# A change to a kernel

A Trainium2 kernel in raw Bass. Each change is traced through the code before it is run; then its result is given, and at the end why.

## The inputs

From the reference program:

~~~python
D_MODEL = 2048
BATCH = 1
SEQ = 256
DEPTH = 1
GRID_W = 64
CTX_LEN = 256
D_MIX = D_MODEL
D_ATTN = D_MIX // 2
D_RWKV = D_MIX - D_ATTN
HEAD_DIM = 64
N_HEADS_A = D_ATTN // HEAD_DIM
N_KV_HEADS = 4
GQA_GROUP = N_HEADS_A // N_KV_HEADS
WINDOW = 128
BLOCK = 128
BAND = BLOCK + 2 * WINDOW
ROPE_BASE = 10000.0
RWKV_HEAD = 64
N_HEADS_R = D_RWKV // RWKV_HEAD
D_DECAY_LORA = max(32, int(round(1.8 * D_RWKV ** 0.5 / 32)) * 32)
D_AAA_LORA = max(32, int(round(1.8 * D_RWKV ** 0.5 / 32)) * 32)
D_GATE_LORA = max(32, int(round(0.6 * D_RWKV ** 0.8 / 32)) * 32)
D_FF = -(-(8 * D_MODEL) // (3 * 256)) * 256
NORM_EPS = 1e-6
LNX_EPS = 64e-5
MASK_VALUE = -1e30
ATTN_SPLITS = (D_ATTN, N_KV_HEADS * HEAD_DIM, N_KV_HEADS * HEAD_DIM)
RWKV_SPLITS = (D_RWKV, D_RWKV, D_RWKV, D_DECAY_LORA, D_DECAY_LORA, D_AAA_LORA, D_AAA_LORA, D_GATE_LORA)
D_IN_ATTN = sum(ATTN_SPLITS)
D_IN_RWKV = sum(RWKV_SPLITS)
D_IN = D_IN_ATTN + D_IN_RWKV
F32 = jnp.float32
DEPTH_2 = 2
def setup_inputs(seed=0):
    out = dict(first_inputs(seed))
    for name, value in second_inputs(seed + 1).items():
        if name != "x":
            out[name + "_2"] = value
    return out
def setup_inputs(seed=0):
    import zlib
    import numpy as np
    out = dict(_drawn_inputs(seed))
    spreads = {}
    factors = {'attn_sink': 8.0,
     'k_a': 4.019,
     'lnx_g': 7.203,
     'lnx_b': 8.0,
     'norm_b_2': 8.0,
     'mem_norm_g_2': 8.0,
     'kv_norm_g_2': 8.0,
     'final_norm_g_2': 2.727}
    for name, (base, spread) in spreads.items():
        noise = np.random.default_rng([zlib.crc32(name.encode()), seed]).standard_normal(out[name].shape)
        drawn = base * np.exp(spread * noise) if base else spread * noise
        out[name] = jnp.asarray(drawn.astype(out[name].dtype))
    for name, factor in factors.items():
        out[name] = (out[name] * factor).astype(out[name].dtype)
    return out
~~~

## The kernel

This version passes the check below. Parts that the changes do not touch are left out, as marked.

~~~python
import itertools
from collections import Counter
from contextlib import ExitStack
import numpy as np
import concourse.bass as bass
from concourse import mybir
F32 = mybir.dt.float32
F32R = mybir.dt.float32r
ALU = mybir.AluOpType
ACT = mybir.ActivationFunctionType
AX = mybir.AxisListType
MUL, ADD, SUB, MAX = ALU.mult, ALU.add, ALU.subtract, ALU.max
# ... lines 13 to 18 left out
SEMAPHORES = (
# ... lines 20 to 31 left out
    + ["pre_mm", "pre_s", "pre_v", "pre_g", "inv_mm", "inv_v", "inv_s", "ld_inv", "zero_v", "xbd_s", "xbd_g", "adv_mm", "adv_s", "adv_v"]
# ... lines 33 to 55 left out
def weight_stream():
# ... lines 57 to 59 left out
    for i, w in enumerate((f"mem{lay}", n, kg) for lay in range(2) for n in range(8) for kg in range(4)):
# ... lines 61 to 73 left out
    for k0, k1 in ((0, 4), (4, 8), (8, 11)):
        if k0 == 0:
            in_turns("ffn1", 0, "ffn3", 0)
        for j in range(max(1, 2 * k0), 2 * k1):
            for i, w in enumerate((name, j, kg) for name in ("ffn1", "ffn3") for kg in range(4)):
# ... lines 79 to 101 left out
    for j, (name, nt, kg) in enumerate(names):
# ... lines 103 to 109 left out
EARLY_LOADS = {GATE + i: (at, free) for i, (at, free) in enumerate((
    (2, ("pre_mm", (7, "v"))), (3, ("pre_v", (7, "bh"))), (4, ("inv_mm", (7, 5, 1, "Xt"))), (5, ("inv_mm", (7, 5, 1, "T1"))),
    (0, ("adv_mm", (7, "U"))), (1, ("adv_mm", (5, "Z")))))}
EARLY_SPLITS = {GATE + i: free for i, free in enumerate((
# ... lines 114 to 171 left out
class Program:
    own_sem = None
    end_sem = None
    def __init__(self, mem, io, out, sems, table, e=None):
        self.A, self.io, self.out, self.sems, self.table = mem.__getitem__, io, out, sems, table
# ... lines 177 to 179 left out
        self.ps = self.A("ps")
        self.names()
    def sig(self, name, key, by=1):
        self.count[name] += by
        if self.live:
            assert self.table[name, key] == self.count[name], (name, key)
        else:
            assert (name, key) not in self.table, (name, key)
            self.table[name, key] = self.count[name]
        return self.sems[name]
# ... lines 190 to 196 left out
    def own(self):
# ... lines 198 to 212 left out
    def X(self, b):
        return self.ps[:, 4 + b, :]
    def G(self, b):
        return self.ps[:, b, :]
    def pair(self, b):
        return self.ps[:, b:b + 2, :].rearrange("p b n -> p (b n)")
# ... lines 219 to 221 left out
    def names(self):
        A = self.A
# ... lines 224 to 259 left out
        for n in ("lw", "t", "u", "Pinv"):
# ... lines 261 to 265 left out
        for p in range(2):
            q = {n: A(n + str(p)).rearrange("p (x c n) -> p x c n", x=2, c=8) for n in
                 ("ar", "AKA", "Xt", "X", "BT")}
# ... lines 269 to 288 left out
    def schedule(self):
# ... lines 290 to 308 left out
        both = [(fb, 0, "B", 128 * fb, "both", 0) for fb in range(2)]
# ... lines 310 to 337 left out
        for n, g in enumerate(outs):
# ... lines 339 to 342 left out
        for part, (k0, k1) in enumerate(((0, 4), (4, 8), (8, 11))):
# ... lines 344 to 376 left out
        before = None
# ... lines 378 to 433 left out
        at = T * (R % 2) if R >= 10 else 0
# ... lines 435 to 445 left out
    def gemm(self, name, nt, kgs, outs, frees, ev, w=256, kbase=0, norm=None):
# ... lines 447 to 451 left out
        for b, at in enumerate(job.banks):
# ... lines 453 to 455 left out
        for at, kg in enumerate(kgs):
# ... lines 457 to 473 left out
    def low(self, job):
        return self.ps[:, job.banks[0]:job.banks[0] + 2, T:2 * T]
    def high(self, job):
        return self.ps[:, job.banks[0]:job.banks[0] + 2, 0:T]
# ... lines 478 to 520 left out
    def tokens(self, n, first=0):
        f, b = (64 * (ck - first) for ck in self.chunks(n))
        return slice(f, f + 64), slice(b + 63, b - 1 if b else None, -1)
# ... lines 524 to 591 left out
    def inv_bank(self, s):
        return self.ps[:, 5 + 2 * s, :]
    def t_bank(self, s):
        return self.ps[:, 4 + 2 * s, 0:256]
    def x_bank(self, s):
        return self.ps[:, 4 + 2 * s, 256:512]
    def own_half(self, n, lv, s, d):
        X = self.A(f"X{n % 2}")[HALF[d], 512 * s:512 * s + 512].rearrange("p (c m) -> p c m", c=8)
        own = self.XD[HALF[d], s, :, 32 * d:32 * d + 32].rearrange("p c (b n) -> p c b n", n=2 ** lv)
        return own, self.even(X, lv)
# ... lines 602 to 664 left out
    def then_rotate(self, g):
        for i, _ in enumerate(g):
# ... lines 667 to 698 left out
        for tiles, after in groups:
# ... lines 700 to 723 left out
        before = None
        for tiles, after in groups:
# ... lines 726 to 802 left out
    def with_split(self, g, k):
        self.used_before = dict(self.used)
        for i, _ in enumerate(g):
# ... lines 806 to 812 left out
    def with_last_mix(self, name, heads):
        steps = 10 if name == "w_out_b" else 6
        for i, _ in enumerate(heads):
# ... lines 816 to 830 left out
SL = [slice(64 * c, 64 * c + 64) for c in range(8)]
HALF = (slice(0, 64), slice(64, 128))
class Tensor(Program):
# ... lines 834 to 891 left out
    def products(self, t, job, outs, w, kg, begun, final):
# ... lines 893 to 897 left out
        for kc in range(4):
            for n, (bi, off, kind, c0, acts, tb) in enumerate(outs):
# ... lines 900 to 912 left out
                if kind[0] == "W":
# ... lines 914 to 917 left out
                    else:
                        r = slice(128 * tb, 128 * tb + 128)
# ... lines 920 to 927 left out
                else:
                    o = self.G(job.banks[bi])[:, off:off + w]
                    r = slice(128 * tb, 128 * tb + 128)
                    pairs = [(o, ah[:, r], hi[:, kc, :]), (o, ah[:, r], lo[:, kc, :]), (o, al[:, r], hi[:, kc, :])]
                for m, (o, x, y) in enumerate(pairs):
# ... lines 933 to 951 left out
    def attn(self):
        def scores(j):
            c, qb = divmod(j, 2)
            for half, r in enumerate(HALF):
# ... lines 956 to 959 left out
            for half, r in enumerate(HALF):
# ... lines 961 to 969 left out
        def products(j):
# ... lines 971 to 976 left out
            for k in range(4):
                for half, r in enumerate(HALF):
# ... lines 979 to 1001 left out
        o = self.G(2)[:, 0:64].rearrange("p (b c h) -> p b c h", b=4, c=8)
        yield
        for c in range(8):
            self.wait_ge("kk_s", ("sq", c))
            for b in range(4):
                m = self.e.matmul(o[:, b, c, :], squares[:, c % 2, 128 * b:128 * b + 128], self.blk[:, ::64], start=True, stop=True)
            m.then_inc(self.sig("kk_mm", c), 1)
            yield
        yield from range(2)
    def key_scales(self):
        squares = self.A("sq")
        for c in range(8):
            self.bank(2 + c % 2, "kk_v", ("kk", c))
            self.wait_ge("kk_s", ("wide", c))
            for b in range(4):
                m = self.e.transpose(self.G(2 + c % 2)[:, 128 * b:128 * b + 128], squares[:, c % 4, 128 * b:128 * b + 128], self.ident)
            m.then_inc(self.sig("kk_mm", ("in", c)), 1)
            yield
    def bonus_a(self, c, k):
        aup = self.A("aup")
        self.bank(k, "out_s", (c, "th"))
        self.bank(k + 1, "out_s", (c, "th"))
        for d, h in enumerate(HALF):
            m = self.e.matmul(self.ps[:, k + d, 0:256], aup[h, 128 * c:128 * c + 128], self.wdad[h, 1, 256:512],
                              start=True, stop=True, skip_group_check=True)
        m.then_inc(self.sig("out_mm", (c, "a")), 1)
    def bonus_v(self, c, k):
        gup, gup2 = self.A("gup"), self.A("gup2")
        self.bank(k, "out_v", (c, "gated"))
        self.bank(k + 1, "out_v", (c, "bonus"))
        o = self.ps[:, k, 0:256]
        self.wait_ge("ld_gup", 1)
        self.wait_ge("ev_v", (("w_gd", 0, 0), ("g", 1)))
        self.e.matmul(o, gup[:, 128 * c:128 * c + 128], self.gd[:, 0, :], start=True, stop=False)
        self.e.matmul(o, gup2[96:128, 128 * c:128 * c + 128], self.gd[96:128, 1, :], start=False, stop=True).then_inc(self.sig("out_mm", (c, "gate")), 1)
        self.wait_ge("out_v", (c, "rk3"))
        self.e.matmul(self.ps[:, k + 1, 0:256], self.blk, self.rk[:, c % 4, :], start=True, stop=True).then_inc(self.sig("out_mm", (c, "rk")), 1)
    def two_banks(self, k, name, key):
        self.bank(k, name, key)
        self.bank(k + 1, name, key)
        return self.ps[:, k:k + 2, :].rearrange("p x (c n) -> p x c n", c=8)
    def pre_lw(self, n, k):
        wup, wd = self.A("wup"), self.A("lora")[:, 0, 64 * n:64 * n + 64]
        self.wait_ge("kk_s", "lora")
        self.wait_ge("ld_rwkv", 3)
        self.two_banks(k, "pre_v", (n, "lw1"))
        for j in range(2):
            for h in HALF:
                m = self.e.matmul(self.ps[h, k + j, :], wd[h, :], wup[h, 512 * j:512 * j + 512], start=True, stop=True)
        m.then_inc(self.sig("pre_mm", (n, "lw")), 1)
    def pre_ab(self, n, k):
        aup, ad = self.A("aup"), self.own_blocks(n // 4)[:, 128 * (n % 4):128 * (n % 4) + 128]
        self.two_banks(k, "pre_v", (n, "ab1"))
        self.by_blocks(k, aup, ad, (n, "ab"))
# ... lines 1056 to 1062 stand in the diff
        self.wait_ge("pre_s", (n, "lw"))
        self.by_blocks(k, self.A("lw"), self.rwc[:, 384:512], (n, "L"))
    def by_feature(self, o, lhs, rhs, name, key):
        for c in range(8):
            for s, r in enumerate(HALF):
                for d, h in enumerate(HALF):
                    m = self.e.matmul(o[h, s, c, :], lhs(r, s, d, c), rhs(r, s, d, c), start=True, stop=True)
        m.then_inc(self.sig(name, key), 1)
    def turned(self, k, src, key):
        for c in range(8):
            at = 128 * (c % 4)
            m = self.e.transpose(self.ps[:, k + c // 4, at:at + 128], src[:, 128 * c:128 * c + 128], self.ident)
        m.then_inc(self.sig("pre_mm", key), 1)
    def pre_v(self, n, k):
        for c in range(4):
            self.wait_ge("ev_v", (("w_v", c, 0), 1))
        self.wait_ge("pre_s", (n, "vb"))
        self.two_banks(k, "pre_s", (n, "vt"))
        self.turned(k, self.A("lw"), (n, "v"))
    def pre_k(self, n, k):
        self.two_banks(k, "pre_s", (n, "kt"))
        self.wait_ge("pre_v", (n, "kh"))
        self.turned(k, self.A("t"), (n, "k"))
    def pre_b(self, n, k):
        self.two_banks(k, "pre_s", (n, "btok"))
        self.wait_ge("pre_v", (n, "bh"))
        self.turned(k, self.A("u"), (n, "b"))
    def pre_bt(self, n, k):
        bh, ar = self.joint["u"], self.sets[n % 2]["ar"]
        o = self.two_banks(k, "pre_v", (n, "BT"))
        self.wait_ge("pre_v", (n, "ar1"))
# ... lines 1094 to 1101 stand in the diff
        self.by_feature(o, lambda r, s, d, c: kh[r, d, c, :], lambda r, s, d, c: ar[r, d, c, :], "pre_mm", (n, "ak"))
    def both_ar(self, n, r, d, c):
        a, b = sorted((AR_AT[n % 2] + 64 * (8 * d + c), ARR_AT + 512 * c + 128 * (n % 2) + 64 * d))
        return self.A("all")[r, a:2 * b - a].rearrange("p (x m) -> p x m", x=2)[:, :, 0:64]
    def two_products(self, n, half, k, lhs, key):
        o = self.ps[:, k:k + 2, :].rearrange("p s (c m) -> p s c m", c=4)
        for c in range(4 * half, 4 * half + 4):
            for s, r in enumerate(HALF):
                for d, h in enumerate(HALF):
                    m = self.e.matmul(o[h, s, c % 4, :], lhs[r, d, c, :], self.both_ar(n, r, d, c), start=True, stop=True)
        m.then_inc(self.sig("pre_mm", key), 1)
    def pre_bt2(self, n, half, k):
        self.two_banks(k, "pre_v", (n, f"bt2{half}"))
        self.wait_ge("pre_v", (n, "ar1"))
        self.wait_ge("pre_v", (n, "arr1"))
        self.two_products(n, half, k, self.joint["u"], (n, f"bt2{half}"))
    def pre_ak2(self, n, half, k):
        self.two_banks(k, "pre_v", (n, f"ak2{half}"))
        self.two_products(n, half, k, self.joint["t"], (n, f"ak2{half}"))
    def inv_t1(self, n, lv, s):
        q, o = self.sets[n % 2], self.t_bank(s).rearrange("p (a m) -> p a m", a=4)
        self.wait_ge("xbd_s", (n, lv, s))
        self.wait_ge("xbd_g", (n, lv, s))
        if lv == 1:
            self.wait_ge("pre_v", (n, "BT" if n < 4 else "bt21"))
        for c in range(8):
            m = self.e.matmul(o[HALF[c % 2], c // 2, :], q["BT"][:, s, c, :], self.XD[:, s, c, :], start=True, stop=True)
        m.then_inc(self.sig("inv_mm", (n, lv, s, "T1")), 1)
    def inv_x(self, n, lv, s):
        q, o = self.sets[n % 2], self.x_bank(s).rearrange("p (a m) -> p a m", a=4)
        self.wait_ge("inv_s", (n, lv - 1, s))
        self.wait_ge("inv_v", (n, lv, s, "T1"))
        for c in range(8):
            m = self.e.matmul(o[HALF[c % 2], c // 2, :], q["Xt"][:, s, c, :], self.T1[:, s, c, :], start=True, stop=True)
        m.then_inc(self.sig("inv_mm", (n, lv, s, "x")), 1)
    def inv_xt(self, n, lv, s):
        X, o = self.A(f"X{n % 2}")[:, 512 * s:512 * s + 512], self.inv_bank(s)
        if lv:
            self.wait_ge("inv_v", (n, lv, s, "x"))
        else:
            self.wait_ge("pre_v", (n, "X"))
            self.wait_ge("pre_s", (n, "X"))
            if n:
                self.wait_ge("inv_s", (n - 1, 5, s))
        for a in range(4):
            m = self.e.transpose(o[:, 128 * a:128 * a + 128], X[:, 128 * a:128 * a + 128], self.ident)
        m.then_inc(self.sig("inv_mm", (n, lv, s, "Xt")), 1)
    def adv_av(self, n, k):
        q = self.sets[n % 2]
        if n == 7:
            for s in range(2):
                self.wait_ge("inv_s", (7, 5, s))
        self.r_out = o = self.two_banks(k, "adv_s", (n, "R"))
        self.wait_ge("pre_v", (n, "AKA" if n < 4 else "ak21"))
        self.wait_ge("pre_s", (n, "vt"))
        for s in range(2):
            for c in range(8):
                for d, h in enumerate(HALF):
                    m = self.e.matmul(o[HALF[c % 2], d, 4 * s + c // 2, :], q["AKA"][h, s, c, :], q["vtok"][h, c, s, :],
# ... lines 1161 to 1163 left out
    def adv_r(self, n, k):
        q, Z, o = self.sets[n % 2], self.joint["Z"], self.r_out
        if n:
            self.wait_ge("adv_v", (n - 1, "z"))
            for crossed in range(2):
                for c in range(8):
                    for s, r in enumerate(HALF):
                        d = s ^ crossed
                        m = self.e.matmul(o[HALF[c % 2], d, 4 * s + c // 2, :], q["ar"][r, d, c, :], Z[r, d, c, :],
# ... lines 1173 to 1178 left out
    def adv_u(self, n, k):
        q, R = self.sets[n % 2], self.joint["R"]
        o = self.two_banks(k, "adv_s", (n, "U"))
# ... lines 1182 to 1184 left out
        for s in range(2):
            for a in range(4):
                for t, r in enumerate(HALF):
                    for d, h in enumerate(HALF):
                        m = self.e.matmul(o[h, t, 4 * s + a, :], q["Xt"][r, s, 2 * a + d, :], R[r, d, 4 * s + a, :], start=True, stop=True)
        m.then_inc(self.sig("adv_mm", (n, "U")), 1)
    def by_token(self, o, lhs, rhs, first, last):
        for c in range(8):
            for d, h in enumerate(HALF):
                for s, r in enumerate(HALF):
                    m = self.e.matmul(o[r, d, c, :], lhs(h, s, c), rhs(h, s, c), start=first and c == 0, stop=last, skip_group_check=True)
# ... lines 1196 to 1204 left out
    def adv_z(self, n, k):
        o = self.two_banks(k, "adv_v", (n, "z1" if n else "z"))
        self.wait_ge("pre_s", (n, "kt"))
        self.by_token(o, self.tokens_of(n, "ktok"), self.tokens_of(n, "vtok"), True, False)
        self.wait_ge("pre_s", (n, "btok"))
        self.wait_ge("adv_s", (n, "U"))
        self.by_token(o, self.tokens_of(n, "btok"), self.solved, False, True).then_inc(self.sig("adv_mm", (n, "Z")), 1)
    def adv_yz(self, n, k):
        q, Z = self.sets[n % 2], self.joint["Z"]
        self.y_out = o = self.two_banks(k, "adv_s" if n < 6 else "adv_v", (n, "y"))
        for c in range(8):
            for d in range(2):
                for r in HALF:
# ... lines 1218 to 1225 left out
    def out_mean(self, p):
# ... lines 1227 to 1238 left out
        for j in range(4):
            at = slice(128 * j, 128 * j + 128)
# ... lines 1241 to 1346 left out
    def dil_head(self, ms, c, h, last):
        at = lambda m: self.ring[m % len(self.ring)]
# ... lines 1349 to 1353 left out
        for qb in range(2):
# ... lines 1355 to 1357 left out
            b = self.pair(6) if qb else self.X(1 - ob)
# ... lines 1359 to 1381 left out
class Scalar(Program):
    own_sem, end_sem = "own_s", "end_s"
    def act(self, out, in_, func, **kw):
        return self.e.activation(out, in_, func, **kw)
    def begin(self):
        self.wait_ge("ld_const", 0)
        self.act(self.tm[0][:, 0:32], self.cst("c", 32), ACT.Tanh, scale=0.5).then_inc(self.sig("silu_s", 0), 1)
# ... lines 1389 to 1411 left out
        bank, group = (self.X(2), 3) if r < 3 else (self.X(0), 7)
# ... lines 1413 to 1416 left out
    def rooted(self, out, in_, scale, i):
        return self.act(out, in_, ACT.Sqrt, scale=scale, bias=self.cst("eps", 2)[:, i:i + 1])
# ... lines 1419 to 1434 left out
    def silu(self, again, half):
        at = slice(1024 * half, 1024 * half + 1024)
        self.wait_ge("ld_c2" if again else "ld_c", 0)
        self.act(self.silu_half[again][:, at], self.silu_in[:, at], ACT.Tanh, scale=0.5).then_inc(self.sig("silu_s", ("rows", again, half)), 1)
# ... lines 1439 to 1459 left out
    def ev_shift2(self, job, dst, c, f):
        self.wait_ge("mm", job.n)
        self.wait_ge("gain_v", "ts")
        for fb in range(2):
            self.act(dst[:, c + fb, :], self.G(job.banks[fb]), ACT.Copy,
                     scale=self.ts_rem[:, f + fb:f + fb + 1]).then_inc(self.sig("own_part", (job.key, fb)), 1)
    def rope_raw(self, R, bank, off, w, scale, key):
        if R >= 4:
            self.wait_ge("rope_v", (R - 4, "add"))
        self.act(self.tm[R % 4], self.G(bank)[:, off:off + w], ACT.Copy, scale=scale).then_inc(self.sig("ev_s", key), 1)
# ... lines 1470 to 1485 left out
    def ev_r(self, job, n):
        self.wait_ge("mm", job.n)
        self.wait_fence(self.hb_free)
        for fb in range(2):
            f = 2 * n + fb
            self.act(self.rT[:, f, :], self.G(job.banks[0])[:, 256 * fb:256 * fb + 256], ACT.Copy,
                     scale=self.ts_rem[:, f:f + 1]).then_inc(self.sig("own_part", (job.key, fb)), 1)
    def ev_gd(self, job):
        self.wait_ge("mm", job.n)
        self.wait_ge("ada_end", BY_PE[-1])
        for fb in range(2):
            self.act(self.gd[:, fb, :], self.G(job.banks[0])[:, 256 * fb:256 * fb + 256], ACT.Copy,
                     scale=self.ts_rem[:, 26 + fb:27 + fb]).then_inc(self.sig("own_part", (job.key, fb)), 1)
    def gd_gates(self):
        key = ("w_gd", 0, 0)
        for fb in range(2):
            self.wait_ge("ev_v", (key, fb - 1))
            self.act(self.gd[:, fb, :], self.gd[:, fb, :], ACT.Tanh, scale=0.5).then_inc(self.sig("own_part", (key, "t", fb)), 1)
    def attn(self):
        def context(j):
# ... lines 1506 to 1510 left out
            self.act(self.pbuf[j % 2][:, :, 256:512], self.ps[:, 4:6, 256:512], ACT.Copy).then_inc(self.sig("at_s", (j, "c")), 1)
        def soft(j):
            c, p, k = j // 2, self.pbuf[j % 2], 8 * (j % 8)
            self.wait_ge("at_v", (j, "nm"))
            for half in range(2):
                self.act(p[:, half, :], p[:, half, :], ACT.Exp, bias=self.cols[:, k + 2 + half:k + 3 + half],
# ... lines 1517 to 1519 left out
            self.act(es, es, ACT.Exp).then_inc(self.sig("at_s", (j, "es")), 1)
# ... lines 1521 to 1548 left out
    def rwkv_lora(self):
        self.wait_ge("ev_v", (("w_wa", 0, 0), 1))
        self.wait_ge("mod_v", LATE - 1)
        f, b = (self.wdad[h].rearrange("p l (o n) -> p l o n", o=2) for h in HALF)
        to_f, to_b = (self.A("lora")[h].rearrange("p l (o n) -> p l o n", o=2) for h in HALF)
# ... lines 1554 to 1558 left out
        for i in range(2):
            a, to = self.wdad[:, 1, 256 * i:256 * i + 256], self.own_blocks(i).rearrange("p (k x n) -> p x k n", k=4, x=2)
            for x in range(2):
                v = (a[:, ::-1] if x else a).rearrange("p (k n) -> p k n", k=4)
                self.act(to[:, x], v, ACT.Copy, scale=self.blk[:, 64 * x:64 * x + 1]).then_inc(
# ... lines 1564 to 1567 left out
    def key_norms(self):
        self.wait_fence(self.hb_free)
        for c in range(8):
            if c >= 2:
                self.wait_ge("kk_mm", c - 2)
            self.act(self.A("sq2")[:, c % 2, :], self.kT[:, c, :], ACT.Square, scale=self.cst("k_k", 8)[:, c:c + 1]).then_inc(self.sig("kk_s", ("sq", c)), 1)
            yield
        yield
        inverse = self.A("inv")
        flat = inverse.rearrange("p b c h -> p (b c h)")
        self.wait_ge("kk_v", "max")
        self.act(flat, flat, ACT.Sqrt).then_inc(self.sig("kk_s", "rt"), 1)
        yield
        for c in range(4):
            self.key_scale(c)
        yield
    def key_scales(self):
        for c in range(8):
            if 2 <= c < 6:
                self.wait_ge("kk_mm", ("in", c - 2))
                self.key_scale(c + 2)
            yield
    def key_scale(self, c):
        self.wait_ge("kk_v", "rc")
        self.act(self.A("sq")[:, c % 4, :].rearrange("p (b h n) -> p b h n", b=4, h=2),
                 self.A("inv")[:, :, c, :].unsqueeze(3).to_broadcast([128, 4, 2, 64]), ACT.Copy).then_inc(self.sig("kk_s", ("wide", c)), 1)
    def bonus_begin(self):
        self.wait_ge("pre_mm", self.last_pre(7))
        self.e.dma_start(self.A("gup"), self.io["g_up"][0:128, :]).then_inc(self.sig("ld_gup", 0, 16), 16)
        self.e.dma_start(self.A("gup2")[96:128, :], self.io["g_up"][128:160, :]).then_inc(self.sig("ld_gup", 1, 16), 16)
        self.wait_ge("pre_mm", (7, "ab"))
        self.wait_ge("pre_v", (7, "arr1"))
        self.wait_ge("inv_mm", (6, 5, 1, "T1"))
    def bonus_a(self, c, k):
        self.wait_ge("out_mm", (c, "a"))
        if c >= 2:
            self.wait_ge("out_v", (c - 2, "rk0"))
        for d in range(2):
            at = 32 + 8 * d + c
            self.act(self.th[:, c % 2, d, :], self.ps[:, k + d, 0:256], ACT.Tanh, bias=self.cols[:, at:at + 1],
                     scale=0.5).then_inc(self.sig("out_s", (c, "th" if d else "th0")), 1)
    def bonus_k(self, c):
        rk = self.rk[:, c % 4, :]
        self.wait_ge("out_v", (c, "rk0"))
        self.act(rk, rk, ACT.Identity, scale=self.cols[:, 16 + c:17 + c], bias=self.cols[:, 24 + c:25 + c]).then_inc(self.sig("out_s", (c, "rk1")), 1)
    def bonus_v(self, c, k):
        self.wait_ge("out_mm", (c, "gate"))
        self.act(self.A(f"gate{c // 4}")[:, c % 4, :], self.ps[:, k, 0:256], ACT.Copy, scale=self.cst("lnx_g", 8)[:, c:c + 1]).then_inc(self.sig("out_s", (c, "gate")), 1)
    def wait_done(self, n):
        if n < 2:
            self.wait_ge("at_mm", (15, "o"))
        else:
            self.wait_ge("adv_mm", self.last_adv(n - 2))
    def pre_lw(self, n, k):
        lw = self.A("lw")
        self.wait_ge("pre_v", (n, "lw1"))
        self.act(lw, lw, ACT.Tanh, scale=0.5).then_inc(self.sig("pre_s", (n, "lw0")), 1)
        self.wait_ge("pre_s", (n, "lw0"))
        self.act(lw, lw, ACT.Identity, scale=-0.5 * DECAY, bias=self.A("hk")[:, 16:17]).then_inc(self.sig("pre_s", (n, "lw")), 1)
    def pre_ab(self, n, k):
        t = self.A("t")
        self.wait_ge("pre_v", (n, "ab1"))
        self.act(t, t, ACT.Tanh, scale=0.5).then_inc(self.sig("pre_s", (n, "t")), 1)
    def pre_decay(self, n, k):
        L = self.ps[:, k:k + 2, :].rearrange("p b (c x n) -> p (b c) x n", c=4, x=2)
        self.wait_ge("pre_mm", (n, "L"))
        if n:
            self.wait_ge("pre_v", (n - 1, "bh"))
        else:
            self.wait_ge("mm", TILES[GATE - 5].n)
        self.act(self.A("Pinv"), self.pair(k), ACT.Exp, scale=-1.0).then_inc(self.sig("pre_s", (n, "Pinv")), 1)
        if n:
            self.wait_ge("pre_v", (n - 1, "arr1" if n > 4 else "pc"))
        self.act(self.PP.rearrange("p x c n -> p c x n")[:, :, :, 1:65], L, ACT.Exp).then_inc(self.sig("pre_s", (n, "PP")), 1)
        v = self.joint["lw"]
        self.act(v[:, 0], self.vT[:, :, 64 * n:64 * n + 64], ACT.Copy).then_inc(self.sig("pre_s", (n, "vf")), 1)
        self.act(v[:, 1], self.vT[:, :, self.tokens(n)[1]], ACT.Copy).then_inc(self.sig("pre_s", (n, "vb")), 1)
    def pre_v(self, n, k):
        self.wait_ge("pre_mm", (n, "v"))
        self.wait_done(n)
        self.act(self.A(f"vtok{n % 2}"), self.pair(k), ACT.Copy).then_inc(self.sig("pre_s", (n, "vt")), 1)
    def pre_k(self, n, k):
        self.wait_ge("pre_mm", (n, "k"))
        self.act(self.A(f"ktok{n % 2}"), self.pair(k), ACT.Copy).then_inc(self.sig("pre_s", (n, "kt")), 1)
    def pre_x(self, n, k):
        if n >= 2:
            self.wait_ge("inv_mm", (n - 2, 5, 1, "Xt"))
        elif n == 0:
            self.wait_ge("mm", TILES[GATE - 1].n)
        self.act(fc16(self.A(f"X{n % 2}"))[:, :, 1::2], self.rwc[:, 224:256].unsqueeze(1).to_broadcast([128, 16, 32]),
                 ACT.Copy).then_inc(self.sig("pre_s", (n, "X")), 1)
    def pre_b(self, n, k):
        self.wait_ge("pre_mm", (n, "b"))
        self.act(self.A(f"btok{n % 2}"), self.pair(k), ACT.Copy).then_inc(self.sig("pre_s", (n, "btok")), 1)
    def inv_xt(self, n, lv, s):
        Xt = self.A(f"Xt{n % 2}")[:, 512 * s:512 * s + 512]
        if lv < 5:
            if lv:
                self.wait_ge("inv_v", (n, lv, s, "x"))
            else:
                self.wait_ge("pre_v", (n, "X"))
                self.wait_ge("pre_s", (n, "X"))
                if n:
                    self.wait_ge("inv_mm", (n - 1, 5, s, "T1"))
                else:
                    self.wait_ge("zero_v", 1)
            self.act(*self.own_half(n, lv + 1, s, 1), ACT.Copy).then_inc(self.sig("xbd_s", (n, lv + 1, s)), 1)
        self.wait_ge("inv_mm", (n, lv, s, "Xt"))
        if lv == 0:
            self.wait_done(n)
        self.act(Xt, self.inv_bank(s), ACT.Copy).then_inc(self.sig("inv_s", (n, lv, s)), 1)
    def adv_r(self, n, k):
        self.wait_ge("adv_mm", (n, "R"))
        if n:
            self.wait_ge("adv_mm", (n - 1, "U"))
        self.act(self.A("R"), self.pair(k), ACT.Copy).then_inc(self.sig("adv_s", (n, "R")), 1)
    def adv_u(self, n, k):
        self.wait_ge("adv_mm", (n, "U"))
        if n:
            self.wait_ge("adv_mm", self.last_adv(n - 1))
        self.act(self.A("U"), self.pair(k), ACT.Copy).then_inc(self.sig("adv_s", (n, "U")), 1)
    def adv_y(self, n, k):
        if n < 6:
            self.wait_ge("adv_mm", (n, "Y"))
            for d, tx in enumerate(self.tokens(n, 4)):
                self.act(self.yT[:, :, tx], fc(self.ps[:, k + d, :]), ACT.Copy).then_inc(self.sig("adv_s", (n, "y" if d else "y0")), 1)
    def out_mean(self, p):
# ... lines 1695 to 1730 left out
    def ev_x(self, job, n, gate, r):
# ... lines 1732 to 1736 left out
        if r == 4:
# ... lines 1738 to 1740 left out
            for c in (2 * n, 2 * n + 1):
                self.act(self.acts["HA"][0][:, c, :], self.xt[:, c, :], ACT.Copy, scale=self.gs[:, 16 + c:17 + c]).then_inc(self.sig("n_hi", (4, c)), 1)
        self.act(self.work4[4 + n % 3][:, 0:2, :], self.xt[:, 2 * n:2 * n + 2, :], ACT.Square).then_inc(self.sig("sq_s", (r, n)), 1)
        if r == 4:
            for c in range(2):
                at = 2 * n + c
                self.act(self.work4[4 + n % 3][:, 2 + c, :], self.xt[:, at, :], ACT.Square,
                         scale=self.cst("final1", 16)[:, at:at + 1]).then_inc(self.sig("sq_s", (5, n) if c else (5, n, 0)), 1)
# ... lines 1749 to 1753 left out
    def glu_gate(self, job, j):
# ... lines 1755 to 1760 left out
        self.act(s[:, 0:2, :], s[:, 2:4, :], ACT.Tanh, scale=0.5).then_inc(self.sig("glu_s", (j, "th")), 1)
# ... lines 1762 to 1781 left out
        at = 8 * lay + n
# ... lines 1783 to 1785 left out
    def finish_on(self, kind, job, m):
        dst = self.ring[m % len(self.ring)]
        self.wait_ge("mm", job.n)
        if kind[:3] != "rot":
            self.ring_free(m)
            self.act(dst, self.low(job), ACT.Copy).then_inc(self.sig("ev_s", (job.key, "low")), 1)
            if kind == "gated":
                self.wait_ge("ev_v", (job.key, "r" if job.key[0] == "w_in_a" else 0))
                self.act(dst, self.gate_sum, ACT.Tanh, scale=0.5).then_inc(self.sig("ev_s", (job.key, "th")), 1)
        else:
            for c in range(2):
# ... lines 1797 to 1799 left out
                self.act(self.tm[R % 4], self.G(job.banks[c])[:, T:2 * T], ACT.Copy, scale=ROT_SCALE[kind]).then_inc(
                    self.sig("ev_s", (job.key, ("low", c))), 1)
    def mem_head(self, h, mk, mv, mq, mg, ch):
# ... lines 1803 to 1809 left out
        if h < 4:
            self.wait_ge("mh_s", "roots")
            for qb in range(2):
                at = slice(256 * qb, 256 * qb + 256)
                self.act(p[:, at], self.X(0)[:, at], ACT.Copy, scale=self.cols[:, 6 + qb:7 + qb]).then_inc(self.sig("mh_s", (h, "p") if qb else (h, "p", 0)), 1)
# ... lines 1815 to 1818 left out
        for qb in range(2):
            pq = p[:, 256 * qb:256 * qb + 256]
            self.act(pq, pq, ACT.Exp, bias=self.cols[:, k + 2 + qb:k + 3 + qb], scale=1.0 / 16,
# ... lines 1822 to 1850 left out
    def dil_head(self, ms, c, h, last):
        for qb in range(2):
            nk, u = qb + 1, 2 * h + qb
            w, k = 128 * nk, 4 * (u % 8)
            b = self.pair(6) if qb else self.X(1 - h % 2)
            p, pt = self.pb[u % 2][:, 0:3 * w], self.pt9[u % 2]
            self.wait_ge("dh_v", (u, "nm"))
            self.act(p, p, ACT.Exp, bias=self.cols[:, k + 1:k + 2], scale=128 ** -0.5,
# ... lines 1859 to 1870 left out
class Vector(Program):
    own_sem, end_sem = "own_v", "end_v"
    def tt(self, out, a, b, op):
        return self.e.tensor_tensor(out, a, b, op)
# ... lines 1875 to 1955 left out
    def silu(self, again, half):
        at = slice(1024 * half, 1024 * half + 1024)
# ... lines 1958 to 1969 left out
    def ada_columns(self, nt):
        r = self.row_sums(nt)
        dst = self.mod[:, 4 * nt:4 * nt + 4].rearrange("p (f t) -> p f t", t=2)[:, :, 0]
        self.tt(dst, r[:, 0], r[:, 1], ADD).then_inc(self.own(), 1)
# ... lines 1974 to 1989 left out
        for t, at in ((0, 0), (1, 16)):
# ... lines 1991 to 2038 left out
    def attn(self):
        negative = self.gs[:, 16:32]
        def scores(j):
# ... lines 2042 to 2047 left out
            self.tt(p[:, :, 0:256], self.ps[:, 4:6, 0:256], bc(self.amask[:, qb, :], 2, 256), ADD).then_inc(self.sig("at_v", (j, "mask")), 1)
# ... lines 2049 to 2079 left out
    def rwkv_begin(self):
        hk = self.A("hk")
        self.e.memset(self.PP[:, :, :, 0], 1.0).then_inc(self.own(), 1)
        self.e.memset(hk[:, 16:17], -0.5 * DECAY).then_inc(self.own(), 1)
        kac = self.cst("k_a", 8)
        for d in range(2):
            self.ts1(hk[:, 0:16].rearrange("p (c x) -> p x c", x=2)[:, d], kac, 0.5, None, MUL).then_inc(self.own(), 1)
    def bonus_constants(self):
        cols, kac = self.cols, self.cst("k_a", 8)
        self.gd_gates()
        for d in range(2):
            self.e.memset(self.XD[HALF[d], :, :, 32 - 32 * d:64 - 32 * d], 0.0).then_inc(self.sig("zero_v", d), 1)
        self.ts1(cols[:, 16:24], kac, 0.5, None, MUL).then_inc(self.own(), 1)
        self.ts1(cols[:, 24:32], kac, -1.0, 2.0, MUL, ADD).then_inc(self.own(), 1)
        self.ts1(cols[:, 32:48], self.cst("a0", 16), 0.5, None, MUL).then_inc(self.own(), 1)
    def key_norms(self):
        inverse = self.A("inv").rearrange("p b c h -> p (b c h)")
        for c in range(9):
            yield
        self.wait_ge("kk_mm", 7)
        self.ts1(inverse, self.G(2)[:, 0:64], 1e-12, None, MAX).then_inc(self.sig("kk_v", "max"), 1)
        self.wait_ge("kk_s", "rt")
        self.e.reciprocal(inverse, inverse).then_inc(self.sig("kk_v", "rc"), 1)
        yield
        yield
    def key_scales(self):
        for c in range(8):
            self.wait_ge("mm", TILES[GATE - 4 + c // 2].n)
            self.wait_ge("kk_mm", ("in", c))
            self.stt(self.A("kk")[:, c, :], self.kT[:, c, :], self.cst("k_k", 8)[:, c:c + 1], self.G(2 + c % 2), MUL, MUL).then_inc(
                self.sig("kk_v", ("kk", c)), 1)
            yield
    def x16(self, v):
        return v.rearrange("p x c n -> p (x c) n")
    def per_feature(self, v):
        return v.rearrange("p (x c) -> p c x", x=2).unsqueeze(3).to_broadcast([128, 8, 2, 64])
    def bank16(self, k):
        return self.pair(k).rearrange("p (c n) -> p c n", c=16)
    def mask(self, at, n):
        return self.rwc[:, at:at + 64].unsqueeze(1).to_broadcast([128, n, 64])
    def wait_done(self, n):
        if n >= 2:
            self.wait_ge("adv_mm", self.last_adv(n - 2))
    def pre_lw(self, n, k):
        if n == 0:
            self.wait_own()
            self.wait_ge("ld_rwkv", 3)
            self.wait_ge("mm", TILES[GATE - 6].n)
        self.wait_ge("pre_mm", (n, "lw"))
        if n:
            self.wait_ge("pre_mm", (n - 1, "v"))
        self.tt(self.A("lw"), self.pair(k), self.A("w0r"), ADD).then_inc(self.sig("pre_v", (n, "lw1")), 1)
    def pre_ab(self, n, k):
        self.wait_ge("pre_mm", (n, "ab"))
        if n:
            self.wait_ge("pre_mm", self.last_pre(n - 1))
        else:
            self.wait_ge("mm", TILES[GATE - 4].n)
        self.tt(self.A("t").rearrange("p (c x n) -> p c x n", c=8, x=2), self.pair(k).rearrange("p (c x n) -> p c x n", c=8, x=2),
                self.per_feature(self.cst("a0", 16)), ADD).then_inc(self.sig("pre_v", (n, "ab1")), 1)
    def pre_decay(self, n, k):
        t, u, kk, tk = self.joint["t"], self.joint["u"], self.A("kk"), self.tokens(n)
        self.wait_ge("pre_s", (n, "t"))
        if n == 0:
            self.wait_ge("kk_v", ("kk", 7))
            self.wait_ge("mm", TILES[GATE - 3].n)
        for d in range(2):
            self.stt(u[:, d], t[:, d], 1.0, kk[:, :, tk[d]], ADD, MUL).then_inc(self.sig("pre_v", (n, f"u{d}")), 1)
    def pre_kd(self, n):
        t, t16, tk = self.joint["t"], fc16(self.A("t")), self.tokens(n)
        self.wait_ge("pre_v", (n, "u1"))
        self.stt(t16, t16, -1.0, bcol(self.A("hk")[:, 0:16], 16, 64), ADD, MUL).then_inc(self.sig("pre_v", (n, "tb")), 1)
        self.wait_ge("pre_v", (n, "tb"))
        for d in range(2):
            self.stt(t[:, d], t[:, d], 1.0, self.kT[:, :, tk[d]], ADD, MUL).then_inc(self.sig("pre_v", (n, f"kd{d}")), 1)
    def pre_kh(self, n):
        t, u, Pinv = self.A("t"), self.A("u"), self.A("Pinv")
        self.wait_ge("pre_v", (n, "kd1"))
        self.wait_ge("pre_s", (n, "Pinv"))
        self.tt(t, t, Pinv, MUL).then_inc(self.sig("pre_v", (n, "kh")), 1)
        self.stt(u, u, -0.5, Pinv, MUL, MUL).then_inc(self.sig("pre_v", (n, "bh")), 1)
    def pre_v(self, n, k):
        ar, kk, tk = self.sets[n % 2]["ar"], self.A("kk"), self.tokens(n)
        self.wait_ge("pre_s", (n, "PP"))
        self.wait_done(n)
        for d in range(2):
            self.tt(ar[:, d], self.PP[:, d, :, 0:64], kk[:, :, tk[d]], MUL).then_inc(self.sig("pre_v", (n, f"ar{d}")), 1)
        if n >= 2:
            self.wait_ge("adv_v", (n - 2, "z"))
        self.e.tensor_copy(self.pcs[n % 2], self.x16(self.PP)[:, :, 64]).then_inc(self.sig("pre_v", (n, "pc")), 1)
    def pre_k(self, n, k):
        if n >= 4:
            tx = self.tokens(n, 4)
            for c in range(4):
                self.wait_ge("ev_v", (("w_r", c, 0), 0))
            for d in range(2):
                self.tt(self.sets[n % 2]["arr"][:, d], self.PP[:, d, :, 1:65], self.rT[:, :, tx[d]], MUL).then_inc(self.sig("pre_v", (n, f"arr{d}")), 1)
    def pre_bt(self, n, k):
        self.wait_ge("pre_mm", (n, "bt"))
        self.tt(fc16(self.A(f"BT{n % 2}")), self.bank16(k), self.mask(256, 16), MUL).then_inc(self.sig("pre_v", (n, "BT")), 1)
    def pre_x(self, n, k):
        X = fc16(self.A(f"X{n % 2}"))[:, :, ::2]
        self.wait_ge("pre_mm", (n, "x"))
        if n >= 2:
            self.wait_ge("inv_mm", (n - 2, 5, 1, "Xt"))
# ... lines 2185 to 2191 stand in the diff
        self.wait_ge("pre_mm", (n, "ak"))
        self.tt(fc16(self.A(f"AKA{n % 2}")), self.bank16(k), self.mask(256, 16), MUL).then_inc(self.sig("pre_v", (n, "AKA")), 1)
    def two_masked(self, n, half, k, own, rest, key):
        o = self.ps[:, k:k + 2, :].rearrange("p s (c x m) -> p x s c m", c=4, x=2)
        first = AR_AT[n % 2] > ARR_AT
        q, cs = self.sets[n % 2], slice(4 * half, 4 * half + 4)
        self.wait_ge("pre_mm", (n, f"{key}{half}"))
        for name, at, x in ((own, 256, first), (rest, 320, not first)):
            mask = self.rwc[:, at:at + 64].unsqueeze(1).unsqueeze(1).to_broadcast([128, 2, 4, 64])
            last = self.tt(q[name][:, :, cs, :], o[:, int(x)], mask, MUL)
            last.then_inc(self.sig("pre_v", (n, f"{key}{half}" if name == rest else f"{key}{half}a")), 1)
    def pre_bt2(self, n, half, k):
        self.two_masked(n, half, k, "BT", "BTr", "bt2")
    def pre_ak2(self, n, half, k):
        self.two_masked(n, half, k, "AKA", "AKAr", "ak2")
    def inv_t1(self, n, lv, s):
        if n == 0 and lv == 1:
            self.wait_ge("ld_inv", 0)
        mask = self.A("rwm")[:, 64 * lv - 64:64 * lv].rearrange("p (t n) -> p t n", t=2).unsqueeze(1).to_broadcast([128, 8, 2, 32])
        both = self.t_bank(s).rearrange("p (c n) -> p c n", c=8).unsqueeze(2).to_broadcast([128, 8, 2, 32])
        self.wait_ge("inv_mm", (n, lv, s, "T1"))
        self.tt(self.T1[:, s].rearrange("p c (t n) -> p c t n", t=2), both, mask, MUL).then_inc(self.sig("inv_v", (n, lv, s, "T1")), 1)
    def inv_x(self, n, lv, s):
        X = self.A(f"X{n % 2}")[:, 512 * s:512 * s + 512].rearrange("p (b e n) -> p b e n", e=2, n=2 ** lv)[:, :, 0, :]
        self.wait_ge("inv_mm", (n, lv, s, "x"))
        self.tt(X, X, self.x_bank(s).rearrange("p (b n) -> p b n", n=2 ** lv), ADD).then_inc(self.sig("inv_v", (n, lv, s, "x")), 1)
    def adv_y(self, n, k):
        if n >= 6:
            self.wait_ge("adv_mm", (n, "Y"))
            self.wait_ge("adv_s", (5, "y"))
            for d, tx in enumerate(self.tokens(n, 4)):
                y = self.yT[:, :, tx]
                self.tt(y, y, fc(self.ps[:, k + d, :]), ADD).then_inc(self.sig("adv_v", (n, "y" if d else "y0")), 1)
    def adv_z(self, n, k):
        Z, z16, pc = self.A("Z"), fc16(self.A("Z")), bcol(self.pcs[n % 2], 16, 64)
        self.wait_ge("adv_mm", (n, "Z"))
        if n == 0:
            self.wait_ge("pre_v", (n, "pc"))
            self.tt(z16, self.bank16(k), pc, MUL).then_inc(self.sig("adv_v", (n, "z")), 1)
        else:
            self.tt(Z, Z, self.pair(k), ADD).then_inc(self.sig("adv_v", (n, "z1")), 1)
            self.wait_ge("adv_v", (n, "z1"))
            self.tt(z16, z16, pc, MUL).then_inc(self.sig("adv_v", (n, "z")), 1)
    def bonus_begin(self):
        self.wait_ge("inv_mm", (6, 5, 1, "Xt"))
    def bonus_a(self, c, k):
        rk = self.rk[:, c % 4, :]
        self.wait_ge("out_s", (c, "th"))
        if c >= 4:
            self.wait_ge("out_mm", (c - 4, "rk"))
        self.tt(rk, self.th[:, c % 2, 0, :], self.th[:, c % 2, 1, :], ADD).then_inc(self.sig("out_v", (c, "rk0")), 1)
    def bonus_k(self, c):
        rk, rkc = self.rk[:, c % 4, :], self.cst("r_k", 8)[:, c:c + 1]
# ... lines 2245 to 2248 left out
    def bonus_v(self, c, k):
        self.wait_ge("out_mm", (c, "rk"))
        b = self.rT[:, c, :]
        self.tt(b, self.ps[:, k + 1, 0:256], self.vT[:, c, 256:512], MUL).then_inc(self.sig("out_v", (c, "bonus")), 1)
        self.wait_ge("out_v", (c, "bonus"))
        self.wait_ge("out_s", (c, "gate"))
        self.stt(b, b, self.cst("lnx_b", 8)[:, c:c + 1], self.ps[:, k, 0:256], ADD, MUL).then_inc(self.sig("out_v", (c, "gated")), 1)
# ... lines 2256 to 2322 left out
    def root_of_sums(self, r):
        self.inverse_root(r)
        if r == 4:
            first, second = self.rst
            self.wait_ge("rms_v", 4)
            self.tt(second, self.X(0)[:, T:2 * T], first, MUL).then_inc(self.sig("rms_v", "once"), 1)
            self.wait_ge("rms_v", "once")
            self.tt(second, second, first, MUL).then_inc(self.sig("rms_v", "scaled"), 1)
# ... lines 2331 to 2333 left out
            self.tt(second, second, first, MUL).then_inc(self.sig("rms_v", 5), 1)
# ... lines 2335 to 2393 left out
    def softmax_rows(self, name, of, acts, p, k, scale):
# ... lines 2395 to 2397 left out
        self.ts1(nm, mx, -scale, None, MUL).then_inc(self.sig(name, (*of, "nm")), 1)
# ... lines 2399 to 2425 left out
    def ret_head(self, h, mq, mk, mv, mg, c, last):
# ... lines 2427 to 2435 left out
        for kb in range(2):
            at = slice(256 * kb, 256 * kb + 256)
# ... lines 2438 to 2447 left out
    def dil_head(self, ms, c, h, last):
        ob, g = h % 2, self.ring[ms[9] % len(self.ring)]
        for qb in range(2):
            nk, u = qb + 1, 2 * h + qb
            w = 128 * nk
            b = self.pair(6) if qb else self.X(1 - ob)
# ... lines 2454 to 2469 left out
class Gpsimd(Program):
    own_sem, end_sem = "own_g", "end_g"
    def inv_xt(self, n, lv, s):
        if lv < 5:
            if lv:
                self.wait_ge("inv_v", (n, lv, s, "x"))
            else:
                self.wait_ge("pre_v", (n, "X"))
                self.wait_ge("pre_s", (n, "X"))
# ... lines 2479 to 2483 left out
    def tt(self, out, a, b, op):
        return self.e.tensor_tensor(out, a, b, op)
# ... lines 2486 to 2544 left out
class Sync(Program):
    def rwkv_load(self):
# ... lines 2547 to 2553 left out
        for i, (dst, name) in enumerate((("wup", "w_up"), ("w0r", "w0"))):
            self.e.dma_start(self.A(dst), self.io[name]).then_inc(self.sig("ld_rwkv", i + 2, 16), 16)
    def schedule(self):
        A, io = self.A, self.io
# ... lines 2558 to 2605 left out
AR_AT = (128 * 256, 32 * 256)
ARR_AT = 104 * 256
# ... lines 2608 to 2615 left out
def memory(nc, base):
    m = {}
    def at(name, off, shape, dt=F32):
# ... lines 2619 to 2629 left out
    for i, n in enumerate(("hbh", "hbl", "hah", "hal")):
# ... lines 2631 to 2658 left out
    for i, n in enumerate(("Xt1", "btok1", "lw", "Pinv", "X1", "BT1", "ktok1", "AKA1", None, "vtok1", "wup", "w0r", "U", "Z")):
        if n:
            at(n, 4 * i * K, [1024])
    for i, n in enumerate(("t", "u", None, "X0")):
        if n:
            at(n, hal + 4 * i * K, [1024])
    for i, n in enumerate(("vtok0", "btok0")):
        at(n, hbh + 8 * K + 4 * i * K, [1024])
    for i, n in enumerate(("BT0", "Xt0", "ktok0", "AKA0")):
        at(n, hbl + 4 * i * K, [1024])
    for i, o in enumerate(AR_AT):
        m[f"ar{i}"] = m["all"][:, o:o + 1024]
# ... lines 2671 to 2689 left out
def bass_program(nc, io, out):
    with ExitStack() as ctx:
# ... lines 2692 to 2694 left out
        mem["ps"] = ctx.enter_context(nc.psum_tensor("ps", [128, 8, 512], F32))[:]
# ... lines 2696 to 2704 left out
def tables():
# ... lines 2706 to 2750 left out
    own = p[:, None, None] // 64 == np.arange(2)[None, :, None]
    c["rwkv_m"] = np.concatenate([(block[lv][:, even[lv]][:, None, :] & own).reshape(128, 64) for lv in range(1, 6)], 1).astype(f)
# ... lines 2753 to 2807 left out
~~~

## The check

Each version is built for the chip and then run in the instruction-level simulator with its race detector on. The run must end, and the outputs must be finite and agree with the reference within bounds. A version can fail by a data race, a semaphore race, a deadlock, NaN or inf, wrong values, a read of memory that it has not written, or a refusal by the build. The simulator fills memory that was never written with NaN and refuses most reads of bytes that still belong to an earlier tile.

## Change 1, to the kernel above

~~~diff
--- before.py
+++ after.py
@@ -1056,7 +1056,10 @@
     def by_blocks(self, k, lhs, rhs, key):
         for c in range(8):
             at = 128 * (c % 4)
-            m = self.e.matmul(self.ps[:, k + c // 4, at:at + 128], lhs[:, 128 * c:128 * c + 128], rhs, start=True, stop=True)
+            for s, r in enumerate(HALF):
+                for d, h in enumerate(HALF):
+                    own, feats = slice(64 * d, 64 * d + 64), slice(128 * c + 64 * s, 128 * c + 64 * s + 64)
+                    m = self.e.matmul(self.ps[r, k + c // 4, at:at + 128][:, own], lhs[h, feats], rhs[h, own], start=True, stop=True)
         m.then_inc(self.sig("pre_mm", key), 1)
     def pre_decay(self, n, k):
         self.two_banks(k, "pre_s", (n, "PP"))
@@ -1094,8 +1097,9 @@
         self.by_feature(o, lambda r, s, d, c: bh[r, d, c, :], lambda r, s, d, c: ar[r, d, c, :], "pre_mm", (n, "bt"))
     def pre_x(self, n, k):
         bh, ar = self.joint["u"], self.sets[n % 2]["ar"]
-        o = self.two_banks(k, "pre_v", (n, "X1"))
-        self.by_feature(o, lambda r, s, d, c: ar[r, d, c, :], lambda r, s, d, c: bh[r, d, c, :], "pre_mm", (n, "x"))
+        self.two_banks(k, "pre_v", (n, "X1"))
+        o = self.ps[:, k, :].rearrange("p (s c m) -> p s c m", s=2, c=8)
+        self.by_feature(o, lambda r, s, d, c: ar[r, d, c, :], lambda r, s, d, c: bh[r, d, c, ::2], "pre_mm", (n, "x"))
     def pre_ak(self, n, k):
         kh, ar = self.joint["t"], self.sets[n % 2]["ar"]
         o = self.two_banks(k, "pre_v", (n, "AKA"))
@@ -2185,7 +2189,7 @@
         elif n == 0:
             self.wait_ge("mm", TILES[GATE - 1].n)
         first, unit = (self.rwc[:, at:at + 32].unsqueeze(1).to_broadcast([128, 16, 32]) for at in (160, 192))
-        self.tt(X, self.bank16(k)[:, :, ::2], first, MUL).then_inc(self.sig("pre_v", (n, "X1")), 1)
+        self.tt(X, self.ps[:, k, :].rearrange("p (b m) -> p b m", b=16), first, MUL).then_inc(self.sig("pre_v", (n, "X1")), 1)
         self.wait_ge("pre_v", (n, "X1"))
         self.tt(X, X, unit, ADD).then_inc(self.sig("pre_v", (n, "X")), 1)
     def pre_ak(self, n, k):
~~~

### Trace

1. The diff, hunk by hunk.
 - Tensor `by_blocks`: each 128x128 product per `c` becomes four 64x64 products over `s` (output partitions `r`, lhs columns `feats`) and `d` (contraction partitions `h`, output columns `own`). It touches banks k and k+1 and semaphore `pre_mm`.
 - Tensor `pre_x`: the output becomes one bank `k`, viewed `p (s c m)` with s=2, c=8, so m=32; the rhs becomes `bh[r, d, c, ::2]`.
 - Vector `pre_x`: the read of `bank16(k)[:, :, ::2]` over two banks becomes bank `k` viewed as 16 blocks of 32.

2. `by_blocks` shapes. For c=5, s=1, d=0: `at` = 128, bank k+1, output `ps[64:128, k+1, 128:256][:, 0:64]`, lhs `lhs[0:64, 704:768]`, rhs `rhs[0:64, 0:64]`. That is K=64, M=64, N=64, giving an output of 64 partitions by 64 columns. Over all trips, s covers both partition halves and d both column halves, so all 128x128 values per c are written.

3. Is the value the same? The old product summed over all 128 contraction rows. The new one for columns `own` of half d keeps only rows `h` of half d. They agree only if rhs is block-diagonal: rows of half d nonzero only in columns of half d. There are two callers.

4. Caller `pre_ab`: rhs is `own_blocks(n // 4)[:, 128*(n%4) : +128]`. Scalar `rwkv_lora` fills it through `.rearrange("p (k x n) -> p x k n", k=4, x=2)`, so each 128-column group is x=0 (64) then x=1 (64). The write is `scale=self.blk[:, 64 * x:64 * x + 1]`. `blk` is used in `key_norms` as `self.blk[:, ::64]` to sum squares per head and in `bonus_v` as the 128x128 head-block ones matrix. Column 0 is therefore 1 on partitions 0-63 and column 64 is 1 on 64-127. The x=0 columns are nonzero only in rows 0-63, which is block-diagonal, matching d=x.

5. Caller `pre_decay`: lhs is `A("lw")`, rhs is `self.rwc[:, 384:512]`, whose table is left out. lhs has partitions holding `pre_lw`'s outputs: `self.ps[h, k + j, :]` with `wd[h, :]`, so half h is direction d with 64 tokens. The consumer reads L as `(c x n)` with x the direction and n=64 tokens. A cumulative sum over tokens of direction x must draw only from rows of half x; otherwise the decay would mix directions. Hence 384:512 has to be block-diagonal for the passing version to be right. This is inferred from use.

6. Accumulation flags. Each quarter uses `start=True, stop=True`. A start clears the bank's bits over the quadrants written, not data. With (s=0,d=0) then (s=0,d=1) in the same bank and quadrants, the columns are disjoint and nothing accumulates, so the cleared bits are harmless. `by_feature` runs single-shot products the same way.

7. Row tiles. d=0 uses array rows 0-63 and d=1 rows 64-127, both writing bank k+c//4 on the same partitions r. The Trainium skill's PSUM page says different row tiles may not access one bank and quadrant at the same time, and raises `PSUM_COLLISION`. Does the check see it? Unchanged `by_feature` writes `o[h, s, c, :]` where `r` is the row tile; its old output put s in separate banks (x=s, bank k+s). That separation matters now: `by_blocks` does not have it. But `by_token` writes `o[r, d, c, :]` with `lhs(h, ...)`, h tied to d, bank d: also separated. `adv_r` writes `o[HALF[c % 2], d, ...]` with row tile r=s and d = s^crossed: for fixed crossed, row tiles again go to separate banks, and the `crossed` loop is outermost, apparently on purpose.

8. `pre_x` now: row tile `r`=s, output `ps[h, k, s-half]`, both s in bank k. For c=0: s=0,d=0 writes partitions 0-63 columns 0:32 from rows 0-63; s=0,d=1 writes partitions 64-127; s=1,d=0 writes partitions 0-63 columns 256:288 from rows 64-127, same bank and quadrant as the first. The old form used banks k and k+1.

9. Do passing lines contain such a pair? `adv_u`: output `o[h, t, ...]`, row r=t, bank t: separated. `adv_av`: lhs on h=d, bank d: separated. `two_products`: r=s, bank s: separated. `pre_lw`: bank k+j, `ps[h]` with row h: row tile and partitions coincide, so separated by quadrant. `bonus_a`: row tile h, bank k+d: separated. `attn` and memory code are unseen. Every visible split-row product keeps the two row tiles apart, and no wait orders the new pairs.

10. Vector `pre_x`: block b = 8s+c at columns 32b; the X view `fc16(...)[:, :, ::2]` is [128,16,32]; the mask is [128,16,32]. rhs `::2` gives 32 even columns, as the old read. One PSUM input only; values agree. Bank k+1's release still rests on `(n,"X1")`, which is sound.

11. Forecast: the arithmetic holds throughout. The first fault met is in `by_blocks` at n=0: two matmuls from row tiles 0 and 64 write one bank on the same partitions with nothing between them, a PSUM bank conflict; `pre_x` repeats it.

Verdict before the run: it fails with a data race (chance of passing: 24 in 100).

### Result

The version failed with a data race.

~~~text
PsumBankConflict: PSUM bank conflict (core 0): PE WRITE(ps) and the earlier PE WRITE(ps) both use PSUM bank 0, partitions 0-31, and nothing orders them: the earlier instruction is PE instruction #3710 and engine PE is only synchronized with PE instructions through #3693. PSUM collision: two Tensor Engine matmuls from different row tiles (stationary operands at SBUF partitions 0 and 64, tiling mode 64x64) write the same PSUM bank quadrant (partitions 0-63 and 0-63) without ordering. The PE array runs different row tiles of one tiling mode concurrently; on trn2 this is NRT error 1004 (PSUM_COLLISION) at 4 or more fp32 columns per matmul and silently wrong sums at 1-2 columns.
Prior Instruction I-7874 :  PE Matmult wait:S[ev_v]>=72 out=[dt.float32@ps_set:[[4096, 64], [1, 64]]] in=[dt.float32@work_70_set+6144:[[7680, 64], [1, 64]], dt.float32@aup_99_set:[[1024, 64], [1, 64]]] start_tensor_calc=True stop_tensor_calc=True tile_size=(64, 64) tile_position=(0, 0) 
Current Instruction I-7875 :  PE Matmult out=[dt.float32@ps_set+64:[[4096, 64], [1, 64]]] in=[dt.float32@work_70_set+497728:[[7680, 64], [1, 64]], dt.float32@aup_99_set+65536:[[1024, 64], [1, 64]]] start_tensor_calc=True stop_tensor_calc=True tile_size=(64, 64) tile_position=(64, 0) 
~~~

## Trying a fix

Steps 7 and 9 found this: `by_blocks` lets row tiles 0 and 64 (I-7874, I-7875) write bank 0, partitions 0-63, unordered. Step 8 found the same pairing in `pre_x`. Binding each row tile to its own bank removes both and adds no wait.

~~~diff
--- before.py
+++ after.py
@@ -1056,9 +1056,8 @@
     def by_blocks(self, k, lhs, rhs, key):
         for c in range(8):
-            at = 128 * (c % 4)
             for s, r in enumerate(HALF):
                 for d, h in enumerate(HALF):
                     own, feats = slice(64 * d, 64 * d + 64), slice(128 * c + 64 * s, 128 * c + 64 * s + 64)
-                    m = self.e.matmul(self.ps[r, k + c // 4, at:at + 128][:, own], lhs[h, feats], rhs[h, own], start=True, stop=True)
+                    m = self.e.matmul(self.ps[r, k + d, 64 * c:64 * c + 64], lhs[h, feats], rhs[h, own], start=True, stop=True)
         m.then_inc(self.sig("pre_mm", key), 1)
     def pre_decay(self, n, k):
@@ -1098,6 +1097,5 @@
     def pre_x(self, n, k):
         bh, ar = self.joint["u"], self.sets[n % 2]["ar"]
-        self.two_banks(k, "pre_v", (n, "X1"))
-        o = self.ps[:, k, :].rearrange("p (s c m) -> p s c m", s=2, c=8)
+        o = self.two_banks(k, "pre_v", (n, "X1"))[:, :, :, 0:32]
         self.by_feature(o, lambda r, s, d, c: ar[r, d, c, :], lambda r, s, d, c: bh[r, d, c, ::2], "pre_mm", (n, "x"))
     def pre_ak(self, n, k):
@@ -1634,5 +1632,5 @@
         self.act(t, t, ACT.Tanh, scale=0.5).then_inc(self.sig("pre_s", (n, "t")), 1)
     def pre_decay(self, n, k):
-        L = self.ps[:, k:k + 2, :].rearrange("p b (c x n) -> p (b c) x n", c=4, x=2)
+        L = self.pair(k).rearrange("p (x c n) -> p c x n", x=2, c=8)
         self.wait_ge("pre_mm", (n, "L"))
         if n:
@@ -1640,5 +1638,5 @@
         else:
             self.wait_ge("mm", TILES[GATE - 5].n)
-        self.act(self.A("Pinv"), self.pair(k), ACT.Exp, scale=-1.0).then_inc(self.sig("pre_s", (n, "Pinv")), 1)
+        self.act(self.A("Pinv").rearrange("p (c x n) -> p c x n", c=8, x=2), L, ACT.Exp, scale=-1.0).then_inc(self.sig("pre_s", (n, "Pinv")), 1)
         if n:
             self.wait_ge("pre_v", (n - 1, "arr1" if n > 4 else "pc"))
@@ -2140,5 +2138,5 @@
         else:
             self.wait_ge("mm", TILES[GATE - 4].n)
-        self.tt(self.A("t").rearrange("p (c x n) -> p c x n", c=8, x=2), self.pair(k).rearrange("p (c x n) -> p c x n", c=8, x=2),
+        self.tt(self.A("t").rearrange("p (c x n) -> p c x n", c=8, x=2), self.pair(k).rearrange("p (x c n) -> p c x n", x=2, c=8),
                 self.per_feature(self.cst("a0", 16)), ADD).then_inc(self.sig("pre_v", (n, "ab1")), 1)
     def pre_decay(self, n, k):
@@ -2190,5 +2188,5 @@
             self.wait_ge("mm", TILES[GATE - 1].n)
         first, unit = (self.rwc[:, at:at + 32].unsqueeze(1).to_broadcast([128, 16, 32]) for at in (160, 192))
-        self.tt(X, self.ps[:, k, :].rearrange("p (b m) -> p b m", b=16), first, MUL).then_inc(self.sig("pre_v", (n, "X1")), 1)
+        self.tt(X, self.bank16(k)[:, :, 0:32], first, MUL).then_inc(self.sig("pre_v", (n, "X1")), 1)
         self.wait_ge("pre_v", (n, "X1"))
         self.tt(X, X, unit, ADD).then_inc(self.sig("pre_v", (n, "X")), 1)
~~~

Row tile `d` now writes only bank `k + d` in `by_blocks`, and row tile `s` only bank `k + s` in `pre_x`, so no pair shares a bank. Three printed readers follow the new x, c, n order, and SBUF layouts and semaphore counts stay. Half-width products remain. The risks are a left-out reader of the old PSUM order and the left-out table behind `rwc[:, 384:512]`, which must be block-diagonal; its use makes that likely. Chance of passing: 86 in 100.

The patched version passed the check.

The pass confirms that binding each row tile to one bank removes the reported conflict, and that the new reading order gives right values. The patched version was not run on a chip. The patch is a cure: both four-way and half-width products stay, and no wait is added. It gives up the packing of `pre_x` into one bank. The `pre_x` hunk was not tested alone, so its need is not proven by a run.

## Why change 1 failed

The deciding rule is in the message and on the PSUM page of the Trainium skill: different row tiles of one tiling mode may not write one bank and quadrant at once. Disjoint columns do not help, and in-order issue does not separate the tiles. Before the change, `by_blocks` contracted all 128 partitions in one instruction, so it had no pair of row tiles, and `pre_x` gave each row tile a bank of its own. A chip would be harmed: the page measured error 1004 at 4 or more fp32 columns, and these products have 64 and 32.

The trace in hindsight. Step 7 decided it and holds. It asked whether the check sees such a pair and left that open; the message settles it. Step 8's second fault in `pre_x` is real by the same rule but was never reached by a run; the patched version does not have it, since `s` picks the bank there. Step 5 rested on the left-out `rwc` table and inferred a block-diagonal 384:512 from its use. The patched version keeps the same four-way split of the operands and passed, which supports steps 4 and 5. Step 9 said openly that parts of the code were unseen, but its claim that every visible product keeps the row tiles apart is too wide. Across the two passes of `crossed` in `adv_r`, both row tiles write each bank on the same partitions, and the lines that might order the passes are left out. Step 11 places the pair at n=0, which is likely; the message does not name n.

To carry over. When a full-height matmul is split into products whose stationary operands start at different partitions, check that the row tiles write different PSUM banks, or different quadrants of one bank, unless something orders their writes. Disjoint columns of one bank are not enough. Check the same after packing two banks of such outputs into one.
